# Placement of the first two hidden-tile low-part subtractions in the Vector engine's first feed-forward pass

A Trainium2 kernel in raw Bass, reviewed for correctness before it was run.

## The reference

~~~python
import numpy as np
import jax
import jax.numpy as jnp
from jax import lax
D_MODEL = 1024
BATCH = 1
SEQ = 512
DEPTH = 2
DEC_BATCH = 8
DEC_SEQ = 4
PAST_LEN = 4096
PAGE_SIZE = 128
HG_HEADS = 4
HG_DK = 128
HG_DV = 128
GLA_HEADS = 4
GLA_DK = 64
GLA_DV = 128
GLA_RANK = 16
GLA_GATE_NORM = 16.0
ML_HEADS = 4
ML_DK = 128
ML_DV = 128
N_BRANCH = 3
BRANCH_W = 512
D_FF = 2816
CHUNK = 64
EPS = 1e-6
NEG_BIG = -1e30
_SPLIT_SIZES = (
    HG_HEADS * HG_DK, HG_HEADS * HG_DK, HG_HEADS * HG_DV, HG_HEADS * HG_DV,
    GLA_HEADS * GLA_DK, GLA_HEADS * GLA_DK, GLA_HEADS * GLA_DV, GLA_HEADS * GLA_DV,
    GLA_RANK,
    ML_HEADS * ML_DK, ML_HEADS * ML_DK, ML_HEADS * ML_DV, ML_HEADS * ML_DV,
    ML_HEADS, ML_HEADS,
    N_BRANCH * D_MODEL,
)
D_IN = int(sum(_SPLIT_SIZES))
_SPLIT_IDX = [int(v) for v in np.cumsum(_SPLIT_SIZES)[:-1]]
kernel_name = "hybrid_hgrn2_gla_mlstm_macaron_step"
def rmsnorm(x, g):
    xf = x.astype(jnp.float32)
    y = xf * lax.rsqrt(jnp.mean(xf * xf, axis=-1, keepdims=True) + EPS)
    return (y * g.astype(jnp.float32)).astype(x.dtype)
def head_rmsnorm(o, g):
    return o * lax.rsqrt(jnp.mean(o * o, axis=-1, keepdims=True) + EPS) * g.astype(jnp.float32)
def split_heads(t, h):
    b, l, _ = t.shape
    return t.reshape(b, l, h, -1).transpose(0, 2, 1, 3)
def merge_heads(t):
    b, h, l, d = t.shape
    return t.transpose(0, 2, 1, 3).reshape(b, l, h * d)
def chunk_len(length):
    return CHUNK if length % CHUNK == 0 else length
def to_chunks(t, c):
    b, h, l = t.shape[:3]
    t = t.reshape((b, h, l // c, c) + t.shape[3:])
    return jnp.moveaxis(t, 2, 0)
def from_chunks(t):
    t = jnp.moveaxis(t, 0, 2)
    b, h, n, c = t.shape[:4]
    return t.reshape((b, h, n * c) + t.shape[4:])
def gated_linear_scan(q, k, v, logf, s0):
    c = chunk_len(q.shape[2])
    tri = jnp.tril(jnp.ones((c, c), dtype=bool))
    def step(s, inp):
        qc, kc, vc, gc = inp
        b = jnp.cumsum(gc, axis=2)
        diff = b[:, :, :, None, :] - b[:, :, None, :, :]
        decay = jnp.exp(jnp.where(tri[:, :, None], diff, NEG_BIG))
        att = jnp.einsum('bhtd,bhsd,bhtsd->bhts', qc, kc, decay)
        o = (jnp.einsum('bhts,bhsv->bhtv', att, vc)
             + jnp.einsum('bhtd,bhdv->bhtv', qc * jnp.exp(b), s))
        b_end = b[:, :, -1:, :]
        s_new = (jnp.exp(b_end[:, :, 0, :])[..., None] * s
                 + jnp.einsum('bhsd,bhsv->bhdv', kc * jnp.exp(b_end - b), vc))
        return s_new, o
    s_fin, o = lax.scan(step, s0, (to_chunks(q, c), to_chunks(k, c), to_chunks(v, c), to_chunks(logf, c)))
    return from_chunks(o), s_fin
def mlstm_scan(q, k, v, logi, logf, c0, n0, m0):
    c = chunk_len(q.shape[2])
    tri = jnp.tril(jnp.ones((c, c), dtype=bool))
    def step(carry, inp):
        cst, n, m = carry
        qc, kc, vc, ic, fc = inp
        b = jnp.cumsum(fc, axis=-1)
        log_d = jnp.where(tri, b[..., :, None] - b[..., None, :] + ic[..., None, :], NEG_BIG)
        inter = b + m[..., None]
        m_t = jnp.maximum(inter, jnp.max(log_d, axis=-1))
        d = jnp.exp(log_d - m_t[..., None])
        w_inter = jnp.exp(inter - m_t)
        qk = jnp.einsum('bhtd,bhsd->bhts', qc, kc) * d
        num = (jnp.einsum('bhts,bhsv->bhtv', qk, vc)
               + w_inter[..., None] * jnp.einsum('bhtd,bhdv->bhtv', qc, cst))
        den = jnp.sum(qk, axis=-1) + w_inter * jnp.einsum('bhtd,bhd->bht', qc, n)
        h = num / jnp.maximum(jnp.abs(den), jnp.exp(-m_t))[..., None]
        m_new = m_t[..., -1]
        w_s = jnp.exp(b[..., -1:] - b + ic - m_new[..., None])
        carry_decay = jnp.exp(b[..., -1] + m - m_new)
        c_new = carry_decay[..., None, None] * cst + jnp.einsum('bhs,bhsd,bhsv->bhdv', w_s, kc, vc)
        n_new = carry_decay[..., None] * n + jnp.einsum('bhs,bhsd->bhd', w_s, kc)
        return (c_new, n_new, m_new), h
    (c_f, n_f, m_f), h = lax.scan(
        step, (c0, n0, m0),
        (to_chunks(q, c), to_chunks(k, c), to_chunks(v, c), to_chunks(logi, c), to_chunks(logf, c)))
    return from_chunks(h), c_f, n_f, m_f
def swiglu_half(x, g, w_up, w_down):
    h = rmsnorm(x, g)
    gate, up = jnp.split(h @ w_up, 2, axis=-1)
    return x + 0.5 * ((jax.nn.silu(gate) * up) @ w_down)
def mixer(h, l, lb, p, st):
    dt = h.dtype
    f32 = lambda t: t.astype(jnp.float32)
    s_hg, s_gla, c_ml, n_ml, m_ml = [f32(s) for s in st]
    (hq, hf, hi, hg, gq, gk, gv, gg, glr, mq, mk, mv, mo, mi, mf, mg) = jnp.split(
        h @ p['w_in'][l], _SPLIT_IDX, axis=-1)
    zf = f32(hf)
    f_hg = lb + (1.0 - lb) * jax.nn.sigmoid(zf)
    log_f = jnp.log(f_hg)
    k_hg = (1.0 - lb) * jax.nn.sigmoid(-zf)
    o_hg, s_hg_new = gated_linear_scan(
        split_heads(jax.nn.silu(f32(hq)), HG_HEADS), split_heads(k_hg, HG_HEADS),
        split_heads(f32(hi), HG_HEADS), split_heads(log_f, HG_HEADS), s_hg)
    o_hg = merge_heads(head_rmsnorm(o_hg, p['hgrn_out_norm'][l])) * jax.nn.silu(f32(hg))
    log_a = jax.nn.log_sigmoid(f32(glr @ p['gla_w_gate_lr'][l]) + f32(p['gla_b_gate'][l])) / GLA_GATE_NORM
    o_gla, s_gla_new = gated_linear_scan(
        split_heads(f32(gq) * (GLA_DK ** -0.5), GLA_HEADS), split_heads(f32(gk), GLA_HEADS),
        split_heads(f32(gv), GLA_HEADS), split_heads(log_a, GLA_HEADS), s_gla)
    o_gla = merge_heads(head_rmsnorm(o_gla, p['gla_out_norm'][l])) * jax.nn.silu(f32(gg))
    logi = (f32(mi) + f32(p['mlstm_b_i'][l])).transpose(0, 2, 1)
    logfm = jax.nn.log_sigmoid(f32(mf) + f32(p['mlstm_b_f'][l])).transpose(0, 2, 1)
    h_ml, c_new, n_new, m_new = mlstm_scan(
        split_heads(f32(mq), ML_HEADS), split_heads(f32(mk) * (ML_DK ** -0.5), ML_HEADS),
        split_heads(f32(mv), ML_HEADS), logi, logfm, c_ml, n_ml, m_ml)
    o_ml = merge_heads(head_rmsnorm(h_ml, p['mlstm_out_norm'][l])) * jax.nn.sigmoid(f32(mo))
    b_, l_, _ = h.shape
    branches = jnp.stack([o_hg, o_gla, o_ml], axis=2).astype(dt)
    proj = jnp.einsum('blcw,cwd->blcd', branches, p['w_branch'][l])
    gates = jax.nn.sigmoid(mg).reshape(b_, l_, N_BRANCH, D_MODEL)
    merged = jnp.einsum('blcd,blcd->bld', gates, proj)
    y = merged @ p['w_out'][l]
    return y, (s_hg_new, s_gla_new, c_new, n_new, m_new)
def trunk(x, states, p):
    lb_soft = jax.nn.softmax(p['hgrn_lb_raw'].astype(jnp.float32), axis=0)
    lb_all = jnp.cumsum(lb_soft, axis=0) - lb_soft[0]
    outs = ([], [], [], [], [])
    for l in range(DEPTH):
        x = swiglu_half(x, p['ffn1_norm'][l], p['ffn1_w_up'][l], p['ffn1_w_down'][l])
        y, st = mixer(rmsnorm(x, p['mix_norm'][l]), l, lb_all[l], p, tuple(s[l] for s in states))
        x = x + y
        x = swiglu_half(x, p['ffn2_norm'][l], p['ffn2_w_up'][l], p['ffn2_w_down'][l])
        for acc, s in zip(outs, st):
            acc.append(s)
    return rmsnorm(x, p['final_norm']), tuple(jnp.stack(a) for a in outs)
def setup_inputs(seed: int = 0) -> dict:
    key = jax.random.key(seed)
    ks = jax.random.split(key, 32)
    nrm = lambda k, shape, scale: jax.random.normal(k, shape, jnp.float32) * scale
    gain = lambda k, shape: 1.0 + nrm(k, shape, 0.02)
    hd = (DEPTH, DEC_BATCH)
    return {
        "x_prompt": nrm(ks[0], (BATCH, SEQ, D_MODEL), 1.0),
        "x_sample": nrm(ks[1], (DEC_BATCH, DEC_SEQ, D_MODEL), 1.0),
        "state_hgrn": nrm(ks[2], hd + (HG_HEADS, HG_DK, HG_DV), 0.5),
        "state_gla": nrm(ks[3], hd + (GLA_HEADS, GLA_DK, GLA_DV), 1.0),
        "state_mlstm_C": nrm(ks[4], hd + (ML_HEADS, ML_DK, ML_DV), 0.5),
        "state_mlstm_n": nrm(ks[5], hd + (ML_HEADS, ML_DK), 0.5),
        "state_mlstm_m": nrm(ks[6], hd + (ML_HEADS,), 1.0),
        "ffn1_norm": gain(ks[7], (DEPTH, D_MODEL)),
        "ffn1_w_up": nrm(ks[8], (DEPTH, D_MODEL, 2 * D_FF), D_MODEL ** -0.5),
        "ffn1_w_down": nrm(ks[9], (DEPTH, D_FF, D_MODEL), D_FF ** -0.5),
        "mix_norm": gain(ks[10], (DEPTH, D_MODEL)),
        "w_in": nrm(ks[11], (DEPTH, D_MODEL, D_IN), D_MODEL ** -0.5),
        "hgrn_lb_raw": nrm(ks[12], (DEPTH, HG_HEADS * HG_DK), 0.1),
        "hgrn_out_norm": gain(ks[13], (DEPTH, HG_DV)),
        "gla_w_gate_lr": nrm(ks[14], (DEPTH, GLA_RANK, GLA_HEADS * GLA_DK), GLA_RANK ** -0.5),
        "gla_b_gate": nrm(ks[15], (DEPTH, GLA_HEADS * GLA_DK), 0.1),
        "gla_out_norm": gain(ks[16], (DEPTH, GLA_DV)),
        "mlstm_b_i": nrm(ks[17], (DEPTH, ML_HEADS), 0.1),
        "mlstm_b_f": jnp.linspace(3.0, 6.0, ML_HEADS, dtype=jnp.float32)[None, :] + nrm(ks[18], (DEPTH, ML_HEADS), 0.1),
        "mlstm_out_norm": gain(ks[19], (DEPTH, ML_DV)),
        "w_branch": nrm(ks[20], (DEPTH, N_BRANCH, BRANCH_W, D_MODEL), BRANCH_W ** -0.5),
        "w_out": nrm(ks[21], (DEPTH, D_MODEL, D_MODEL), D_MODEL ** -0.5),
        "ffn2_norm": gain(ks[22], (DEPTH, D_MODEL)),
        "ffn2_w_up": nrm(ks[23], (DEPTH, D_MODEL, 2 * D_FF), D_MODEL ** -0.5),
        "ffn2_w_down": nrm(ks[24], (DEPTH, D_FF, D_MODEL), D_FF ** -0.5),
        "final_norm": gain(ks[25], (D_MODEL,)),
    }
def reference(x_prompt, x_sample, state_hgrn, state_gla, state_mlstm_C, state_mlstm_n, state_mlstm_m,
              ffn1_norm, ffn1_w_up, ffn1_w_down, mix_norm, w_in, hgrn_lb_raw, hgrn_out_norm,
              gla_w_gate_lr, gla_b_gate, gla_out_norm, mlstm_b_i, mlstm_b_f, mlstm_out_norm,
              w_branch, w_out, ffn2_norm, ffn2_w_up, ffn2_w_down, final_norm):
    p = dict(ffn1_norm=ffn1_norm, ffn1_w_up=ffn1_w_up, ffn1_w_down=ffn1_w_down, mix_norm=mix_norm,
             w_in=w_in, hgrn_lb_raw=hgrn_lb_raw, hgrn_out_norm=hgrn_out_norm,
             gla_w_gate_lr=gla_w_gate_lr, gla_b_gate=gla_b_gate, gla_out_norm=gla_out_norm,
             mlstm_b_i=mlstm_b_i, mlstm_b_f=mlstm_b_f, mlstm_out_norm=mlstm_out_norm,
             w_branch=w_branch, w_out=w_out, ffn2_norm=ffn2_norm, ffn2_w_up=ffn2_w_up,
             ffn2_w_down=ffn2_w_down, final_norm=final_norm)
    bp = (DEPTH, BATCH)
    zero_states = (
        jnp.zeros(bp + (HG_HEADS, HG_DK, HG_DV), jnp.float32),
        jnp.zeros(bp + (GLA_HEADS, GLA_DK, GLA_DV), jnp.float32),
        jnp.zeros(bp + (ML_HEADS, ML_DK, ML_DV), jnp.float32),
        jnp.zeros(bp + (ML_HEADS, ML_DK), jnp.float32),
        jnp.zeros(bp + (ML_HEADS,), jnp.float32),
    )
    y_prompt, ps = trunk(x_prompt, zero_states, p)
    y_sample, ss = trunk(x_sample, (state_hgrn, state_gla, state_mlstm_C, state_mlstm_n, state_mlstm_m), p)
    return (y_prompt, y_sample, ps[0], ps[1], ps[2], ps[3], ps[4], ss[0], ss[1], ss[2], ss[3], ss[4])
_drawn_inputs = setup_inputs
def setup_inputs(seed=0):
    import zlib
    import numpy as np
    out = dict(_drawn_inputs(seed))
    spreads = {}
    factors = {'ffn1_norm': 2.777,
     'hgrn_out_norm': 17.89,
     'gla_out_norm': 20.216,
     'mlstm_out_norm': 23.489,
     'ffn2_norm': 5.245,
     'final_norm': 7.84}
    for name, (base, spread) in spreads.items():
        noise = np.random.default_rng([zlib.crc32(name.encode()), seed]).standard_normal(out[name].shape)
        drawn = base * np.exp(spread * noise) if base else spread * noise
        out[name] = jnp.asarray(drawn.astype(out[name].dtype))
    for name, factor in factors.items():
        out[name] = (out[name] * factor).astype(out[name].dtype)
    return out
~~~

## The kernel before

This version passed the check below.

Parts that the change does not touch are left out, as marked.

~~~python
import itertools
import numpy as np
from contextlib import ExitStack
import concourse.bass as bass
from concourse import mybir
F32, F32R, U8 = mybir.dt.float32, mybir.dt.float32r, mybir.dt.uint8
ALU = mybir.AluOpType
ACT = mybir.ActivationFunctionType
P = 128
D_MODEL, D_FF, DEPTH = 1024, 2816, 2
SEQ, DEC_B, DEC_T = 512, 8, 4
SMP = DEC_B * DEC_T
TOK = SEQ + SMP
HALF = TOK // 2
KT = D_MODEL // P
HEADS, CH = 4, 128
NCH = SEQ // CH
LEVELS = 7
S_LEVELS = 2
EPS = 1e-6
ROOT_EPS = 1e-3 * (P // 32) ** 0.5
TINY = 1e-36
HUGE = 1e37
FF_BLOCK = 8
FF_TILES = D_FF // P
FF_LAST = FF_TILES - 2 * FF_BLOCK
FFN_PIECES = 2 * FF_TILES + 3 * KT
HALF_FAST, FAST = FF_TILES // 2 - 1, FF_TILES - 2
EXTRA = 2 * (FAST - HALF_FAST)
FFN_TILES = FFN_PIECES - 2 * FAST
FFN1_T0 = (-EXTRA, 0)
UP_AT = (2, 18, 34)
HALF_AT = (-1, 3, 7)
DOWN_AT = ((4, 12, 20), (10, 26, 40))
FAST_AT = (0, FF_BLOCK - 2, 2 * FF_BLOCK - 2, FAST)
AHEAD = 1
A11, S2, S1, A12, S3, S4, A22 = range(7)
HALF_DVE, HALF_POOL = 4, 3
BY_DVE, BY_POOL = (A11, A12, S3, S4, A22), (S2, S1)
DVE_LO, POOL_LO = len(BY_DVE), len(BY_POOL)
# ... lines 41 to 43 left out
HQ, SMALL, HI, HF, HG, GQ, GK, GG, GV = 0, 4, 5, 9, 13, 17, 19, 21, 25
MIX_TILES = 102
MIX_PIECES = 90
MIX_T0 = MIX_P0 = FFN_TILES
FFN2_T0, FFN2_P0 = MIX_T0 + MIX_TILES, MIX_P0 + MIX_PIECES
TILES, STREAM = FFN2_T0 + FFN_TILES, FFN2_P0 + FFN_TILES
MIX_D0 = FFN_PIECES
FFN2_D0 = MIX_D0 + MIX_PIECES
PIECES = FFN2_D0 + FFN_PIECES
TILE_BASE = [EXTRA + l * TILES for l in range(DEPTH)]
PIECE_BASE = [EXTRA + l * STREAM for l in range(DEPTH)]
SUM_STEPS, THREE_STEPS = 6, 2
SUMS_AT = tuple(range(8, 80, 3))
G0, G1, B2, WO = 29, 62, 86, 94
ONE = 1
RING = 2
RAW = 2
assert TILES % 2 == 0 and STREAM % 2 == 0 and RING == RAW == 2
PG = {"next ffn1": 0, "mix": 8, "ffn2": 16}
P_HN, P_BG, P_BI, P_BF, P_LR = 24, 27, 29, 30, 31
NPAR = P_LR + 256
C_ID, C_DIAG, C_NEG = 0, 128, 256
C_NEGS = C_NEG + 128
C_SEL = C_NEGS + 32
C_BM = C_SEL + 512
NCONST = C_BM + 8
# ... lines 70 to 80 left out
HALVES_BEHIND = (
# ... lines 82 to 105 left out
TILE_LIST = mixer_tiles()
TILE_AT = {x: t for t, x in enumerate(TILE_LIST)}
ML_AT = {t: x[1] for t, x in enumerate(TILE_LIST) if x[0] == "ml"}
GATE_AT = {G0 + m: (0, m) for m in range(KT)}
GATE_AT.update({t: x[1:] for t, x in enumerate(TILE_LIST) if x[0] == "g"})
GATE_TILE = {x: t for t, x in GATE_AT.items()}
def first_use(x):
    return x[0] != "none" and (x[0] != "b" or x[2] % 2 == 0 or x[1:] == (2, KT - 1))
PIECE_AT = list(itertools.accumulate(int(first_use(x)) for x in TILE_LIST))
PIECE_AT = [n - 1 for n in PIECE_AT]
# ... lines 116 to 134 left out
DRAM_AT = {p: dram_of(x) for p, x in zip(PIECE_AT, TILE_LIST) if x[0] != "none"}
SINGLE = {PIECE_AT[TILE_AT["b", 2, m]]: m % 2 for m in (KT - 2, KT - 1)}
# ... lines 137 to 152 left out
ORDER = mixer_order()
STATE_AT = {HG: 0, GQ: 1, GG: 2, GV: 3}
ONE_SIDED = ("tile", "part", "branch", "out", "stab", "exps")
STEP_NO = {s: i for i, s in enumerate([s for s in ORDER if s[0] not in ONE_SIDED])}
NSTEPS = len(STEP_NO)
assert PIECE_AT[-1] == MIX_PIECES - 1 and len(TILE_LIST) == MIX_TILES
NONE_AT = TILE_AT["none",]
# ... lines 160 to 170 left out
def build(nc, wst, xT, par_d, lb_d, const_d, lvm_d, fg_d, st_h, st_g, st_c, st_n, st_m,
          yT, p_h, p_g, p_c, p_n, s_h, s_g, s_c, s_n, s_m, x_keep):
    ctx = ExitStack()
    with ctx:
# ... lines 175 to 260 left out
        SETS = [setA, setB, setA]
# ... lines 262 to 265 left out
        KB = [kbuf[:, :, :], R1[1][:, 2:4, :], R1[2]]
        KTOK = [R1[0], R1[1][:, 0:2, :], kbuf[:, :, :]]
        OB = [R1[0], kbuf[:, :, :], kbuf[:, :, :]]
        OH = [oh[0], oh[1], oh[0]]
        OL = [olo[0], olo[1], olo[0]]
        dps = [ctx.enter_context(nc.psum_tensor(f"dense{i}", [P, 2, 512], F32)) for i in range(2)]
        SA = ctx.enter_context(nc.psum_tensor("SA", [P, 2, 512], F32))
        SB = ctx.enter_context(nc.psum_tensor("SB", [P, 2, 512], F32))
        def sem(name):
            return ctx.enter_context(nc.semaphore(name))
# ... lines 276 to 349 left out
        w_sums = nc.dram_tensor("w_sums", (4, (2 * DEPTH - 1) * FAST, P, 512), F32, kind="Internal").ap()
# ... lines 351 to 569 left out
        def _(pe):
# ... lines 571 to 603 left out
            def ffn(L, t0, p0, norm_no, which):
# ... lines 605 to 610 left out
                def fast(i):
                    n = PAIR0[f] + i
                    h0, h1 = slice(0, HALF), slice(HALF, TOK)
                    T = [[w[which][:, :, j, :] for j in (0, 3, 1, 2)] for w in (Th, Tl)]
# ... lines 615 to 703 left out
            def step(L, s):
# ... lines 705 to 710 left out
                Q, K, V = R0[br], KB[br], R2[br]
# ... lines 712 to 883 left out
        def _(act):
            ch = Chain(act, alink)
            LN_EXP = "natural_log_exp_and_others"
# ... lines 887 to 1296 left out
        def _(dve):
# ... lines 1298 to 1303 left out
            TT, TS, STT = dve.tensor_tensor, dve.tensor_scalar, dve.scalar_tensor_tensor
# ... lines 1305 to 1312 left out
            def ssq_end():
                ch.sync()
                dve.sem_inc(ssq_ready, 1)
            def scaled_lo(dst, hi, m, g, n, his=norm_hi, los=norm_lo):
                dve.wait_ge(his, n * KT + (m + 1))
                STT(dst[:, m, :], X[:, m, :], g, f32(hi[:, m, :]), ALU.mult, ALU.subtract).then_inc(los, 1)
            def mix_norm(L):
                n, g0, rs = L * 3 + 1, PG["mix"], tmp[:, 2, :]
                def h(k):
                    if k > 1:
                        dve.wait_ge(norm_lo, n * KT + (k - 1))
                    STT(tmp[:, k % 2, :], X[:, k, :], par[:, g0 + k:g0 + k + 1], rs,
                        ALU.mult, ALU.mult).then_inc(norm_h, 1)
                def lo(k):
                    dve.wait_ge(norm_hi, n * KT + (k + 1))
                    TT(Hl[:, k, :], tmp[:, k % 2, :], f32(Hh[:, k, :]), ALU.subtract).then_inc(norm_lo, 1)
                def hq_scale(t):
                    g = MIX_T0 + t
                    dve.wait_ge(tile_done, ONE + TILE_BASE[L] + (g + 1))
                    TT(halves(R0[0][:, t, :]), dps[g % 2][:, :, 0:HALF], halves(rs), ALU.mult).then_inc(
                        slot_free[g % 2], 1)
                def hq_gate(t):
                    dve.wait_ge(sig_done, L * 16 + (t + 1))
                    TT(R0[0][:, t, :], R0[0][:, t, :], R1[0][:, t, :], ALU.mult).then_inc(hq_mul, 1)
                dve.wait_ge(rs_ready, n + 1)
                hq_scale(0)
                h(0); h(1); lo(0); h(2); lo(1); h(3); lo(2)
                hq_scale(1)
                h(4); lo(3); h(5); lo(4)
                hq_scale(2)
                h(6); lo(5); h(7); lo(6); lo(7)
                hq_scale(3)
                for t in range(SMALL):
                    hq_gate(t)
                dve.wait_ge(hq_mul, L * SMALL + SMALL)
            def first_lows(f, m):
                for q in {3: (A11,), 4: (A12, S3), 5: (S4, A22)}.get(m, ()):
                    low(f, 0, q)
            def low(f, i, q):
                dve.wait_ge(q_hi, (PAIR0[f] + i) * 7 + (q + 1))
                TT(Sl[:, q, :], slot(q), f32(Sh[:, q, :]), ALU.subtract).then_inc(q_lo, 1)
            def bounds():
                for j in range(4):
                    ch.did(dve.tensor_copy(stack[j * SMP:(j + 1) * SMP, :], ident[0:SMP, 0:SMP]))
                ch.did(dve.memset(own_key, 0.0))
                ch.did(TT(own[0:SMP, :], bmask[0:SMP, 0:4], bmask[0:SMP, 4:8], ALU.add))
                ch.link(TT(pairs, bmask[0:SMP, 0:DEC_B:2], bmask[0:SMP, 1:DEC_B:2], ALU.add))
                ch.link(TT(half_of[0:SMP, :], pairs[:, 0:4:2], pairs[:, 1:4:2], ALU.add))
                for j in range(4):
                    g = slice(j * SMP, (j + 1) * SMP)
                    if j:
                        ch.did(dve.tensor_copy(own[g, :], own[0:SMP, :]))
                        ch.did(dve.tensor_copy(half_of[g, :], half_of[0:SMP, :]))
                    if j % 2 == 0:
                        ch.did(dve.tensor_copy(own_key[g, :], own[0:SMP, :]))
                ch.sync()
                ch.did(dve.tensor_copy(selr[:, 0:HEADS], stack[:, 0:HEADS]))
                ch.did(dve.tensor_copy(selr[64:P, HEADS:2 * HEADS], stack[64:P, 0:HEADS]))
                a, b = lbt[:, 0:4], lbt[:, 4:8]
                ch.link(TT(lbt[:, 16:20], a, b, ALU.max))
                ch.did(TT(lbt[:, 8:12], a, lbt[:, 16:20], ALU.subtract))
                ch.did(TT(lbt[:, 12:16], b, lbt[:, 16:20], ALU.subtract))
                ch.sync()
                dve.sem_inc(const_ready, 1)
                dve.wait_ge(const_ready, 2)
                ch.link(TT(lbt[:, 16:20], lbt[:, 8:12], lbt[:, 12:16], ALU.add))
                ch.link(dve.reciprocal(lbt[:, 16:20], lbt[:, 16:20]))
                ch.did(TT(lbt[:, 8:12], lbt[:, 8:12], lbt[:, 16:20], ALU.mult))
                ch.did(TT(lbt[:, 12:16], lbt[:, 12:16], lbt[:, 16:20], ALU.mult))
                ch.sync()
                ch.link(TT(lbs[:, 1, :], lbt[:, 8:12], lbt[:, 12:16], ALU.add))
                ch.did(TT(lbs[:, 0, :], lbt[:, 8:12], lbt[:, 8:12], ALU.subtract))
                ch.did(TT(lbs[:, 1, :], lbs[:, 1, :], lbt[:, 8:12], ALU.subtract))
                ch.sync()
            def layer_constants(L):
                if L == 0:
                    dve.wait_ge(consts_in, 96)
                    dve.tensor_copy(lvm[:, :].rearrange("p (a b) -> p a b", a=2), kbuf[:, 0:2, 0:448]).then_inc(lvm_done, 1)
                    dve.wait_ge(lvm_done, 1)
                ch.did(dve.tensor_copy(par[:, 0:31].unsqueeze(1), parL[:, L:L + 1, :]))
                ch.sync()
            def layer_bounds(L):
                ch.link(dve.tensor_copy(lbc[:, 0:4].unsqueeze(1), lbs[:, L:L + 1, :]))
                ch.link(TS(lbc[:, 4:8], lbc[:, 0:4], -1.0, 1.0, ALU.mult, ALU.add))
                dve.sem_inc(dve_began, 1)
            def ffn(L, t0, norm_no, which):
                rs = halves(tmp[:, 2, :])
                h0, h1 = slice(0, HALF), slice(HALF, TOK)
                def combined(g, steps=range(4)):
                    base = f * 8 + 4 * g
                    A, B = (tx[:, :, 4 + 2 * g + a, :] for a in range(2))
                    if steps[0] == 0:
                        dve.wait_ge(t_ab, f * 8 + 4 * g + 4)
                        TT(A[:, :, h0], A[:, :, h0], A[:, :, h1], ALU.subtract).then_inc(t_sum, 1)
                        dve.wait_ge(t_sum, base + 1)
                        TT(A[:, :, h1], A[:, :, h1], B[:, :, h1], ALU.subtract).then_inc(t_sum, 1)
                        dve.wait_ge(t_sum, base + 2)
                    if steps[-1] == 3:
                        TT(B[:, :, h1], B[:, :, h1], A[:, :, h0], ALU.add).then_inc(t_sum, 1)
                        dve.wait_ge(t_sum, base + 3)
                        TT(B[:, :, h0], B[:, :, h1], B[:, :, h0], ALU.subtract).then_inc(t_sum, 1)
                def combined_lo(g):
                    dve.wait_ge(t_hi, f * 2 + g + 1)
                    TT(Tl[which][:, 2 * g:2 * g + 2, :, :].rearrange("p k a b -> p k (a b)"),
                       tx[:, :, 4 + 2 * g:6 + 2 * g, :].rearrange("p k a b -> p k (a b)"),
                       f32(Th[which][:, 2 * g:2 * g + 2, :, :]).rearrange("p k a b -> p k (a b)"),
                       ALU.subtract).then_inc(t_lo, 1)
                def gate_scaled(t, j, bank=dps[0]):
                    dve.wait_ge(tile_done, ONE + TILE_BASE[L] + (t0 + 1) + t)
                    TT(halves(tmp[:, 4 + j, :]), bank[:, :, 0:HALF], rs, ALU.mult).then_inc(slot_free[0], 1)
                def gate(f, j):
                    dve.wait_ge(silu_done, f + 1)
                    TT(tmp[:, 4 + j, :], tmp[:, 4 + j, :], tmp[:, 2, :], ALU.mult).then_inc(ffn_gate, 1)
                def value(f, t, j, bank=dps[1]):
                    dve.wait_ge(tile_done, ONE + TILE_BASE[L] + (t0 + 2) + t)
                    dve.wait_ge(ffn_gate, f + 1)
                    TT(halves(tmp[:, j, :]), bank[:, :, 0:HALF], halves(tmp[:, 4 + j, :]),
                       ALU.mult).then_inc(slot_free[1], 1)
                def hidden_lo(f, j, at):
                    dve.wait_ge(ffn_hi, f + 1)
                    TT(Al[:, at, :], tmp[:, j:j + 1, :], f32(Ah[:, at, :]), ALU.subtract).then_inc(ffn_lo, 1)
                def weights(n):
                    dve.wait_ge(pair_in, n * 32 + 32)
                    dve.sem_inc(dve_began, 1)
                    dve.wait_ge(q_lo_pool, ONE + n * HALF_POOL)
                    TT(wsum[:, 0, :], pair[:, 2, :], pair[:, 3, :], ALU.add).then_inc(w_sum, 1)
                    dve.wait_ge(w_sum, n * 4 + 1)
                    TT(wsum[:, 1, :], wsum[:, 0, :], pair[:, 0, :], ALU.add).then_inc(w_sum, 1)
                    TT(pair[:, 2, :], pair[:, 0, :], pair[:, 2, :], ALU.add).then_inc(w_sum, 1)
                    dve.wait_ge(w_sum, n * 4 + 2)
                    TT(wsum[:, 2, :], pair[:, 1, :], wsum[:, 1, :], ALU.add).then_inc(w_sum, 1)
                    for q, src in ((A11, pair[:, 0, :]), (S2, wsum[:, 1, :]), (S1, wsum[:, 0, :]),
                                   (A12, pair[:, 1, :])):
                        dve.wait_ge(q_hi, n * 7 + (q + 1))
                        TT(Sl[:, q, :], src, f32(Sh[:, q, :]), ALU.subtract).then_inc(q_lo, 1)
                def product(n, k):
                    dve.wait_ge(prod_done, 7 + n * 7 + k)
                f = 2 * L + which
                alternate = f == 0
                def products(i, a, b, ahead=True):
                    n = PAIR0[f] + a + i
                    t = L * (2 * FF_TILES) + (which * FF_TILES + 2 + a) + i
                    j = a % 2
                    U, V, G, root = tmp[:, 3, :], tmp[:, j, :], tmp[:, 4 + j, :], tmp[:, 2, :]
                    product(n, 2)
                    dve.wait_ge(prod_copy, n * 2 + 1)
                    TT(U[:, h1], SA[:, 1, h0], U[:, h0], ALU.subtract).then_inc(prod_read, 1)
                    if ahead:
                        low(f, a + i + 1, A11)
                    product(n, 4)
                    TT(G[:, h0], SA[:, 0, h0], root[:, h0], ALU.mult).then_inc(prod_read, 1)
                    if ahead:
                        low(f, a + i + 1, A12)
                    product(n, 5)
                    TT(V[:, h0], SA[:, 1, h0], U[:, h0], ALU.subtract).then_inc(prod_read, 1)
                    dve.wait_ge(prod_copy, n * 2 + 2)
                    dve.wait_ge(prod_read, 5 + n * 5 + 3)
                    TT(V[:, h1], V[:, h0], V[:, h1], ALU.subtract).then_inc(pair_mid, 1)
                    if ahead:
                        low(f, a + i + 1, S3)
                    product(n, 6)
                    TT(U[:, h1], SB[:, 0, h0], U[:, h1], ALU.subtract).then_inc(prod_read, 1)
                    dve.wait_ge(prod_read, 5 + n * 5 + 4)
                    TT(G[:, h1], U[:, h1], root[:, h1], ALU.mult).then_inc(pair_mid, 1)
                    if ahead:
                        low(f, a + i + 1, S4)
                    dve.wait_ge(silu_done, t + 1)
                    TT(G, G, root, ALU.mult).then_inc(ffn_gate, 1)
                    product(n, 7)
                    dve.wait_ge(pair_mid, n * 3 + 1)
                    TT(V[:, h0], V[:, h0], SB[:, 1, h0], ALU.subtract).then_inc(prod_read, 1)
                    dve.wait_ge(prod_read, 5 + n * 5 + 5)
                    dve.wait_ge(ffn_gate, t + 1)
                    TT(V, V, G, ALU.mult).then_inc(pair_mid, 1)
                    if ahead:
                        low(f, a + i + 1, A22)
                    hidden_lo(t, j, hidden_at(i, a, b))
                combined(0)
                dve.wait_ge(rs_ready, norm_no + 1)
                dve.sem_inc(dve_began, 1)
                for b, nf in enumerate((FF_BLOCK, FF_BLOCK, FF_LAST)):
                    f0 = L * (2 * FF_TILES) + (which * FF_TILES + b * FF_BLOCK)
                    if b == 0:
                        gate_scaled(0, 0)
                        combined(1, range(2))
                        if alternate:
                            gate_scaled(2, 1, SA)
                        gate(f0, 0)
                        value(f0, 0, 0)
                        combined(1, range(2, 4))
                        combined_lo(0)
                        if not alternate:
                            gate_scaled(2, 1)
                            combined_lo(1)
                        gate(f0 + 1, 1)
                        value(f0 + 1, 2, 1, SB if alternate else dps[1])
                        if alternate:
                            combined_lo(1)
                            layer_constants(L)
                            weights(HALF_AT[0] + 1)
                        hidden_lo(f0, 0, slice(0, 1))
                        hidden_lo(f0 + 1, 1, slice(1, 2))
                        if which == 0 and not alternate:
                            layer_constants(L)
                    if alternate:
                        def alternating(i, made=False):
                            def at(x):
                                return slice(x, x + 1) if isinstance(x, int) else bass.ds(x, 1)
                            n = HALF_AT[b] + i
                            t = f0 + i * 2
                            if not made:
                                weights(n)
                            gate_scaled(UP_AT[b] + i * 2, 0)
                            gate(t, 0)
                            product(n, 2)
                            dve.wait_ge(prod_copy, n * 2 + 1)
                            TT(tmp[:, 3, h1], SA[:, 1, h0], tmp[:, 3, h0], ALU.subtract).then_inc(prod_read, 1)
                            value(t, UP_AT[b] + i * 2, 0)
                            hidden_lo(t, 0, at(i * 2))
                            product(n, 4)
                            TT(tmp[:, 5, h0], SA[:, 0, h0], tmp[:, 2, h0], ALU.mult).then_inc(prod_read, 1)
                            product(n, 5)
                            TT(tmp[:, 1, h0], SA[:, 1, h0], tmp[:, 3, h0], ALU.subtract).then_inc(prod_read, 1)
                            dve.wait_ge(prod_copy, n * 2 + 2)
                            dve.wait_ge(prod_read, 5 + n * 5 + 3)
                            TT(tmp[:, 1, h1], tmp[:, 1, h0], tmp[:, 1, h1], ALU.subtract).then_inc(pair_mid, 1)
                            product(n, 6)
                            TT(tmp[:, 3, h1], SB[:, 0, h0], tmp[:, 3, h1], ALU.subtract).then_inc(prod_read, 1)
                            dve.wait_ge(prod_read, 5 + n * 5 + 4)
                            TT(tmp[:, 5, h1], tmp[:, 3, h1], tmp[:, 2, h1], ALU.mult).then_inc(pair_mid, 1)
                            dve.wait_ge(silu_done, t + 2)
                            TT(tmp[:, 5, :], tmp[:, 5, :], tmp[:, 2, :], ALU.mult).then_inc(ffn_gate, 1)
                            product(n, 7)
                            dve.wait_ge(pair_mid, n * 3 + 1)
                            TT(tmp[:, 1, h0], tmp[:, 1, h0], SB[:, 1, h0], ALU.subtract).then_inc(prod_read, 1)
                            dve.wait_ge(prod_read, 5 + n * 5 + 5)
                            dve.wait_ge(ffn_gate, t + 2)
                            TT(tmp[:, 1, :], tmp[:, 1, :], tmp[:, 5, :], ALU.mult).then_inc(pair_mid, 1)
                            hidden_lo(t + 1, 1, at(i * 2 + 1))
                        if b == 0:
                            alternating(1, made=True)
                        with dve.Fori(2 if b == 0 else 0, nf // 2) as i:
                            alternating(i)
                    else:
                        with dve.Fori(0, (FAST_AT[b + 1] - FAST_AT[b]) // 2 - (b == 2)) as i:
                            for j in range(2):
                                products(i * 2, FAST_AT[b] + j, b)
                        if b == 2:
                            products(0, FAST - 2, b)
                            products(0, FAST - 1, b, False)
                    if b == 0 and which == 0:
                        if L == 0:
                            bounds()
                        layer_bounds(L)
                    if b < 2:
                        with dve.Fori(0, 2) as i:
                            for j in range(4):
                                dve.wait_ge(tile_done, ONE + TILE_BASE[L] + (t0 + DOWN_AT[alternate][b] + j + 1) + i * 4)
                                xs = X[:, bass.ds(i * 4 + j, 1), :].rearrange("p a (b c) -> p (a b) c", b=2)
                                STT(xs, dps[j % 2][:, :, 0:HALF], 0.5, xs, ALU.mult,
                                    ALU.add).then_inc(slot_free[j % 2], 1)
                ssq_start()
                for m in range(KT):
                    t = t0 + DOWN_AT[alternate][2] + m
                    dve.wait_ge(tile_done, ONE + TILE_BASE[L] + (t + 1))
                    STT(halves(X[:, m, :]), dps[m % 2][:, :, 0:HALF], 0.5, halves(X[:, m, :]), ALU.mult,
                        ALU.add).then_inc(slot_free[m % 2], 1)
                    dve.wait_ge(slot_free[m % 2], ONE + TILE_BASE[L] // 2 + (t // 2 + 1))
                    if m == KT - 1 and not which:
                        square_sum(norm_no + 1, m)
                    if norm_no + 1 == 3 * DEPTH:
                        pass
                    elif which:
                        scaled_lo(Hl, Hh, m, par[:, m:m + 1], norm_no + 1)
                    else:
                        scaled_lo(Ml, Mh, m, par[:, PG["mix"] + m:PG["mix"] + m + 1], L, pre_hi, pre_lo)
                    if m < KT - 1 or (which and norm_no + 1 < 3 * DEPTH):
                        square_sum(norm_no + 1, m)
                    if which and L + 1 < DEPTH:
                        first_lows(f + 1, m)
            def tile(L, t):
                g = MIX_T0 + t
                slot = g % 2
                ps = dps[slot][:, :, 0:HALF]
                free = slot_free[slot]
                silu_no = ([*range(HQ, SMALL), *range(HF, HG), *range(HG, GQ), *range(GG, GV)])
                if t in silu_no:
                    dve.wait_ge(sig_done, L * 16 + (silu_no.index(t) + 1))
                    if t in range(HF, HG):
                        i = t - HF
                        dve.wait_ge(free, ONE + TILE_BASE[L] // 2 + (g // 2 + 1))
                        ch.did(TS(kbuf[:, i, :], kbuf[:, i, :], lbc[:, 4 + i:5 + i], None, ALU.mult))
                        ch.did(TS(R1[0][:, i, :], R1[0][:, i, :], lbc[:, 4 + i:5 + i], lbc[:, i:i + 1],
                                  ALU.mult, ALU.add))
                        return
                    dst = R3[0][:, t - HG, :] if t < GQ else R3[1][:, t - GG, :]
                    TT(halves(dst), ps, halves(tmp[:, t % 2, :]), ALU.mult).then_inc(free, 1)
                elif t == SMALL:
                    dve.wait_ge(tile_done, ONE + TILE_BASE[L] + (g + 1))
                    ch.did(dve.tensor_copy(halves(glr[:, :]), dps[slot][0:16, :, 0:HALF]))
                    ch.did(dve.tensor_copy(halves(rows[0:4, 0, :]), dps[slot][32:36, :, 0:HALF]))
                    ch.did(dve.tensor_copy(halves(rows[0:4, 1, :]), dps[slot][64:68, :, 0:HALF]))
                    ch.sync()
                    dve.sem_inc(free, 1)
                    dve.sem_inc(lr_used, 2)
            def tree(ap, op, width, levels, first=1):
                for l in range(first, levels + 1):
                    bs, hf = 1 << l, 1 << (l - 1)
                    v = ap[:, 0:width].rearrange("p (n b) -> p n b", b=bs)
                    ch.link(TT(v[:, :, hf:bs], v[:, :, hf:bs],
                               v[:, :, hf - 1:hf].to_broadcast([HEADS, width // bs, hf]), op))
            def rows_step(L):
                z = setB
                for i in range(2):
                    bias = par[:, P_BG + i:P_BG + i + 1]
                    bank = (SA, SB)[i][:, :, 0:HALF]
                    ch.did(TS(halves(z[:, i, :]), bank, bias, 0.0, ALU.add, ALU.min))
                ch.sync()
                dve.sem_inc(la_1, 1)
                r = rows
                bf = par[0:4, P_BF:P_BF + 1]
                ch.did(TS(r[0:4, 3, :], r[0:4, 1, :], bf, 0.0, ALU.add, ALU.min))
                dve.wait_ge(la_2, L * 1 + 1)
                ch.did(TT(z[:, 4:6, :], z[:, 0:2, :], z[:, 6:8, :], ALU.subtract))
                ch.sync()
                dve.sem_inc(la_3, 1)
                for e in range(2):
                    q = setB[64 * (1 - e):64 * (1 - e) + 64, e:4:2, :]
                    ch.did(dve.memset(q, 0.0))
            def stabiliser(L):
                r = rows
                bi = par[0:4, P_BI:P_BI + 1]
                ch.sync()
                dve.wait_ge(row_y, L + 1)
                ch.link(TT(r[0:4, 1, :], r[0:4, 3, :], r[0:4, 2, :], ALU.subtract))
                tree(r[0:4, 1, :], ALU.add, TOK, S_LEVELS)
                tree(r[0:4, 1, :], ALU.add, SEQ, LEVELS, S_LEVELS + 1)
                ch.link(STT(r[0:4, 4, :], r[0:4, 0, :], bi, r[0:4, 1, :], ALU.add, ALU.subtract))
                ch.link(dve.tensor_copy(r[0:4, 2, :], r[0:4, 4, :]))
                tree(r[0:4, 2, :], ALU.max, TOK, S_LEVELS)
                tree(r[0:4, 2, :], ALU.max, SEQ, LEVELS, S_LEVELS + 1)
                ch.link(dve.memset(mch[:, 0:1], 0.0))
                for c in range(NCH):
                    cs, e = slice(c * CH, (c + 1) * CH), (c + 1) * CH - 1
                    ch.link(TS(r[0:4, 2, cs], r[0:4, 2, cs], mch[:, c:c + 1], None, ALU.max))
                    ch.did(TT(mch[:, c + 1:c + 2], r[0:4, 2, e:e + 1], r[0:4, 1, e:e + 1], ALU.add))
                    ch.sync()
                dve.wait_ge(m_in, L * 32 + 32)
                sv = [r[0:4, i, SEQ:TOK].rearrange("p (b t) -> p b t", t=DEC_T) for i in range(6)]
                m0b = m0[:, :].unsqueeze(2).to_broadcast([HEADS, DEC_B, DEC_T])
                ch.link(TT(sv[2], sv[2], m0b, ALU.max))
                ch.did(TT(mO[:, 1:].unsqueeze(2), sv[2][:, :, 3:4], sv[1][:, :, 3:4], ALU.add))
                ch.did(dve.tensor_copy(mO[:, 0:1], mch[:, NCH:NCH + 1]))
                ch.did(TT(r[0:4, 3, :], r[0:4, 1, :], r[0:4, 2, :], ALU.add))
                ch.sync()
                for c in range(NCH):
                    cs, e = slice(c * CH, (c + 1) * CH), (c + 1) * CH - 1
                    ch.did(TS(r[0:4, 1, cs], r[0:4, 2, cs], -1.0, mch[:, c:c + 1], ALU.mult, ALU.add))
                    ch.did(TS(r[0:4, 0, cs], r[0:4, 4, cs], r[0:4, 2, e:e + 1], None, ALU.subtract))
                ch.did(TT(sv[1], m0b, sv[2], ALU.subtract))
                ch.did(TT(sv[0], sv[4], sv[2][:, :, 3:4].to_broadcast([HEADS, DEC_B, DEC_T]), ALU.subtract))
                ch.link(TS(wparts[0:4, :], r[0:4, 2, :], -1.0, None, ALU.mult))
                ch.did(STT(wparts[32:36, :], r[0:4, 2, :], -1.0, f32(wparts[0:4, :]), ALU.mult, ALU.subtract))
                ch.sync()
                dve.sem_inc(row_x, 1)
            def qkt_update(br, l):
                w = TOK if l <= S_LEVELS else SEQ
                bs, hf = 1 << l, 1 << (l - 1)
                def bl(ap):
                    return ap[:, :, 0:w].rearrange("p h (n b) -> p h n b", b=bs)
                T = R1[br] if br == 0 else R1[1][:, 0:2, :]
                for e in range(1 if br == 0 else 2):
                    n, ps, hs = (P, slice(0, P), slice(0, 4)) if br == 0 else (64, slice(64 * e, 64 * e + 64),
                                                                              slice(e, 4, 2))
                    q, t = bl(R0[br][ps, hs, :]), bl(T[ps])
                    ch.did(TT(q[:, :, :, hf:bs], q[:, :, :, hf:bs],
                              t[:, :, :, 0:1].to_broadcast([n, t.shape[1], w // bs, hf]), ALU.mult))
                k, t = bl(KB[br]), bl(T)
                ch.did(TT(k[:, :, :, 0:hf], k[:, :, :, 0:hf],
                          t[:, :, :, hf:hf + 1].to_broadcast([P, t.shape[1], w // bs, hf]), ALU.mult))
                ch.sync()
                t = bl(T)
                ch.did(TT(t[:, :, :, 0], t[:, :, :, 0], t[:, :, :, hf], ALU.mult))
                ch.sync()
            def own_queries(br, h):
                ch.did(dve.tensor_copy(qm[:, :].rearrange("p (b t) -> p b t", b=DEC_B)[:, :, 0:DEC_T],
                                       R0[br][:, h, SEQ:TOK].rearrange("p (b t) -> p b t", t=DEC_T)))
            def step(L, s):
                kind, br, h = s
                no = L * NSTEPS + STEP_NO[s]
                Q, K, V, Tk, O = R0[br], KB[br], R2[br], KTOK[br], OB[br]
                nt = 2 if br == 1 else 4
                dve.wait_ge(pe_step, ONE + no + 1)
                ch.sync()
                if kind == "rows":
                    rows_step(L)
                elif kind == "v":
                    if (br, h) == (0, 0):
                        ch.did(dve.memset(qm[:, :], 0.0))
                    dve.wait_ge(v_hi, L * 18 + (br * 2 + h) * 3 + 3)
                    hi = vst[0:SMP, 2 * h:2 * h + 2, :].rearrange("p a b -> p (a b)")
                    for g in (slice(SMP, 2 * SMP), slice(3 * SMP, P)):
                        ch.did(TT(vst[g, 2 * h:2 * h + 2, :].rearrange("p a b -> p (a b)"),
                                  SB[0:SMP, 0, 0:2 * P], f32(hi), ALU.subtract))
                elif kind == "cols":
                    ch.did(dve.tensor_copy(colG[:, :], SA[:, 0, 0:16]))
                    ch.did(dve.tensor_copy(colW[:, :], SA[:, 0, 32:48]))
                    ch.did(dve.tensor_copy(colS[:, 0:4], SA[:, 1, 0:4]))
                    for e in range(2):
                        ch.did(TS(colK[:, 4 * e:4 * e + 4], SA[:, 1, 32:36], half_of[:, e:e + 1], None, ALU.mult))
                    ch.did(dve.tensor_copy(nS[:, :], SB[:, 0, 0:SMP]))
                    ch.did(TT(wparts[96:100, :], rows[0:4, 1, :], f32(row_hi[0:4, :]), ALU.subtract))
                elif kind == "d":
                    a = attQ[:, 2 * h:2 * h + 2, :].rearrange("p h (c t) -> p h c t", t=CH)
                    ch.did(TT(a, SA[:, :, :].rearrange("p h (c t) -> p h c t", t=CH),
                              ident.unsqueeze(1).unsqueeze(1).to_broadcast([P, 2, NCH, CH]), ALU.mult))
                    if h == 0:
                        ch.did(TT(attS,
# ... lines 1731 to 1739 left out
                elif kind == "lv":
# ... lines 1741 to 1760 left out
                    if h == LEVELS:
                        T = R1[br][:, 0:nt, :]
# ... lines 1763 to 1804 left out
                elif kind == "un":
                    U = SA[:, 0, 0:16].rearrange("p (h c) -> p h c", c=4)
# ... lines 1807 to 1937 left out
def weight_stream(a):
    out = np.zeros((DEPTH, PIECES, P, 8, P), np.float32)
    for l in range(DEPTH):
# ... lines 1941 to 1944 left out
        def ffn(up, down):
            nonlocal n
            up, down = _tiles(up), _tiles(down)
            for f0, nf in ((0, FF_BLOCK), (FF_BLOCK, FF_BLOCK), (2 * FF_BLOCK, FF_LAST)):
                for f in range(f0, f0 + nf):
                    put(up[:, f]); n += 1
                    put(up[:, FF_TILES + f]); n += 1
                for m in range(KT):
                    put(down[f0:f0 + nf, m]); n += 1
        ffn(a["ffn1_w_up"][l], a["ffn1_w_down"][l])
        w = a["w_in"][l]
# ... lines 1956 to 2002 left out
def kernel(**inputs):
# ... lines 2004 to 2035 left out
    args = [nc.dram_tensor(k, v.shape, mybir.dt.from_np(v.dtype), kind="ExternalInput").ap() for k, v in arrays.items()]
# ... lines 2037 to 2042 left out
    args += [nc.dram_tensor(k, s, F32, kind="ExternalOutput").ap() for k, s in outs.items()]
    args.append(nc.dram_tensor("x_keep", (P, KT, TOK), F32, kind="Internal").ap())
# ... lines 2045 to 2054 left out
~~~

## The change

In the first feed-forward pass (`alternate`), the Vector engine used to wait for the rounded hidden tiles of the first two features before starting the first alternating step. The change keeps that order for the other passes. In the alternating pass it postpones the two `hidden_lo` subtractions into the `made=True` step, after the first product has been combined out of PSUM and before `value` takes over `tmp[:, 0, :]`. The gate scaling and the first PSUM read then no longer queue behind the two hidden tiles, so TensorE gets its banks back earlier.

~~~diff
--- before.py
+++ after.py
@@ -1509,10 +1509,11 @@
                         if alternate:
                             combined_lo(1)
                             layer_constants(L)
                             weights(HALF_AT[0] + 1)
-                        hidden_lo(f0, 0, slice(0, 1))
-                        hidden_lo(f0 + 1, 1, slice(1, 2))
+                        else:
+                            hidden_lo(f0, 0, slice(0, 1))
+                            hidden_lo(f0 + 1, 1, slice(1, 2))
                         if which == 0 and not alternate:
                             layer_constants(L)
                     if alternate:
                         def alternating(i, made=False):
@@ -1526,8 +1527,11 @@
                             gate(t, 0)
                             product(n, 2)
                             dve.wait_ge(prod_copy, n * 2 + 1)
                             TT(tmp[:, 3, h1], SA[:, 1, h0], tmp[:, 3, h0], ALU.subtract).then_inc(prod_read, 1)
+                            if made:
+                                hidden_lo(f0, 0, slice(0, 1))
+                                hidden_lo(f0 + 1, 1, slice(1, 2))
                             value(t, UP_AT[b] + i * 2, 0)
                             hidden_lo(t, 0, at(i * 2))
                             product(n, 4)
                             TT(tmp[:, 5, h0], SA[:, 0, h0], tmp[:, 2, h0], ALU.mult).then_inc(prod_read, 1)
~~~

## The check

The check is the build for the chip, then a run in the instruction-level simulator with its race detector on. The run must end, and the outputs must be finite and agree with the reference within bounds. The ways it can end:

A. it passes
B. a data race: two accesses to the same memory (SBUF, PSUM or DRAM) that nothing orders, a PSUM bank conflict among them
C. a semaphore race: a wait that different increments can meet, or an increment or clear that is not ordered with a wait and can change what the wait sees
D. deadlock or hang: instructions wait on each other for ever, whether the build finds the cycle, the simulator stops, or the run times out
E. NaN or inf turns up in an output or on the way
F. wrong values: finite, but they differ from the reference by more than the check allows
G. a read of memory that was never written or still holds another tile's data, or an access out of bounds
H. the build refuses the kernel: no space, an operand or instruction that the hardware rules do not allow, or a check of the builder such as low-precision accumulation
I. the chip stops the program with an error

## The review, before the run

**Scope.** `made=True` occurs once: `alternating(1, made=True)` with b = 0, L = 0 and which = 0. There n = HALF_AT[0] + 1 = 0 and t = f0 + 2. The other three passes take the `else:` and are unchanged.

**Counts.** The two moved calls still run once each, before `hidden_lo(t, 0, ...)`. `ffn_lo` therefore passes through the same values in the same feature order. `ffn_hi` waits stay f0+1, f0+2, f0+3. `prod_read`, `slot_free`, `ffn_gate` and `pair_mid` totals are unchanged. Safe.

**Indices and build.** Slices 0:1 and 1:2 of `Al` and `Ah` are the same as before. `f0` is a Python value captured at b = 0. Nothing new is allocated, and the arithmetic is identical. Safe.

**Deadlock.** `gate_scaled(4, 0)`, `gate`, `product(0, 2)` and `prod_copy` ≥ 1 now precede the two subtractions. The weight split for n = 0 (`weights(0)`) and `combined_lo(1)` are already issued, so TensorE has its operands. A hang needs ScalarE to wait on `ffn_lo` before the first silu or before the first product copy. That code is not shown, but nothing visible asks for it.

**`tmp[:, 0, :]`, the least trusted place.** After the change the sequence is:
- `hidden_lo(f0, 0, ...)` reads `tmp[:, 0, :]`.
- `hidden_lo(f0 + 1, 1, ...)` reads `tmp[:, 1, :]`.
- `value(t, 4, 0)` writes all of `tmp[:, 0, :]`.

The waits between that read and that write are these:
- `ffn_hi` ≥ f0+2 concerns the rounding of feature f0+1.
- `tile_done` concerns an up-projection tile, which does not depend on `ffn_lo`.
- `ffn_gate` ≥ t+1 comes from `gate(t, 0)`, which is issued before the subtraction.

None of them shows that the first subtraction has finished reading. Only issue order on the Vector engine remains.

The old order did have an edge. `gate_scaled` followed the subtractions and incremented `slot_free[0]`. Silu works on that tile, `gate` waited on `silu_done`, and `value` waited on `ffn_gate`.

This kernel consistently guards a read followed by an overwrite on the same engine:
- `h(k)` in `mix_norm` waits `norm_lo` ≥ n*KT + (k-1) before reusing `tmp[:, k % 2, :]`.
- `combined` waits `t_sum` ≥ base+1 before overwriting `A[:, :, h1]`, although that subtraction does not use the first result.
- `products` waits `pair_mid` ≥ n*3+1 before rewriting `V[:, h0]`.

Those waits suggest that the detector does not accept issue order. Here the matching wait on `ffn_lo` ≥ f0+1 is missing.

**`tmp[:, 1, :]`.** ScalarE appears to copy a product into `tmp[:, 1, h1]`, signalled by `prod_copy` = 2. Previously the silu wait on `gate_scaled` implied that `hidden_lo(f0 + 1, 1)` was done. Now `gate_scaled` and the first `prod_read` both come before that read. Unless ScalarE waits on `ffn_lo`, or rounds feature t before that copy, this is a second unordered pair. The Vector write `tmp[:, 1, h0]` is covered: it follows `ffn_hi` ≥ t+1, which depends on `value(t)`.

**`tmp[:, 4, :]` and `tmp[:, 3, :]`.** The moved subtractions touch neither tile. `gate_scaled(4, 0)` follows the last reader, `value(f0, 0, 0)`, through the `t_sum` and `w_sum` waits. Safe.

**PSUM.** SA[:, 1] is read before the moved work, with its `prod_read` increment unchanged. The subtractions use SBUF only. No new bank conflict.

**Numerics and uninitialised reads.** `ffn_hi` still gates each `Ah` read. If issue order holds in execution, values are unchanged.

The likely first report is a race on `tmp`, between a moved subtraction's read and a following write.

A 23%, B 63%, C 2%, D 8%, E 1%, F 2%, G 0.5%, H 0.5%, I 0%.

Forecast: B

## The result

The version failed with a data race.

~~~text
RaceCondition: Single-core race (core 0)
WRITE(tmp_67) without proper synchronization with prior op READ(tmp_67) which is DVE instruction #51, but this WRITE is only synchronized with DVE instructions through #49.
Prior Instruction I-31105 : DVE TensorTensor wait:S[ffn_hi]>=1 out=[dt.float32r@Al_117_set:[[4352, 128], [1, 544]]] in=[dt.float32@tmp_67_set:[[3264, 128], [1, 544]], dt.float32@Ah_116_set:[[4352, 128], [1, 544]]] op=AluOpType.subtract  update:S[ffn_lo]++1
Current Instruction I-31110 : DVE TensorTensor wait:S[ffn_gate]>=3 out=[dt.float32@tmp_67_set:[[3264, 128], [1, 544]]] in=[dt.float32@dense1_set:[[1024, 128], [512, 2], [1, 272]], dt.float32@tmp_67_set+2176:[[3264, 128], [1, 544]]] op=AluOpType.mult  update:S[slot_free1]++1
~~~

## The repair

A later version passed the same check. Against the failing version:

~~~diff
--- before.py
+++ after.py
@@ -1525,18 +1525,19 @@
                                 weights(n)
                             gate_scaled(UP_AT[b] + i * 2, 0)
                             gate(t, 0)
                             product(n, 2)
                             dve.wait_ge(prod_copy, n * 2 + 1)
                             TT(tmp[:, 3, h1], SA[:, 1, h0], tmp[:, 3, h0], ALU.subtract).then_inc(prod_read, 1)
                             if made:
                                 hidden_lo(f0, 0, slice(0, 1))
                                 hidden_lo(f0 + 1, 1, slice(1, 2))
+                                dve.wait_ge(ffn_lo, f0 + 2)
                             value(t, UP_AT[b] + i * 2, 0)
                             hidden_lo(t, 0, at(i * 2))
                             product(n, 4)
                             TT(tmp[:, 5, h0], SA[:, 0, h0], tmp[:, 2, h0], ALU.mult).then_inc(prod_read, 1)
                             product(n, 5)
                             TT(tmp[:, 1, h0], SA[:, 1, h0], tmp[:, 3, h0], ALU.subtract).then_inc(prod_read, 1)
                             dve.wait_ge(prod_copy, n * 2 + 2)
                             dve.wait_ge(prod_read, 5 + n * 5 + 3)
                             TT(tmp[:, 1, h1], tmp[:, 1, h0], tmp[:, 1, h1], ALU.subtract).then_inc(pair_mid, 1)
~~~

## Why

The reported pair is the first moved subtraction and `value` in the `made=True` step.

**Identifying the pair.** With L = 0, which = 0 and b = 0, `f0` is 0, and `alternating(1, made=True)` has t = 2. The prior instruction waits `S[ffn_hi]>=1` and reads `tmp` at offset 0 over 544 columns. That is `hidden_lo(f0, 0, slice(0, 1))`, since `TOK` is 512 + 32 = 544. The current instruction waits `S[ffn_gate]>=3`, reads `dense1` and `tmp_67_set+2176`, and writes `tmp` at offset 0. Since 2176 is 4 × 544, it reads `tmp[:, 4, :]` and writes `tmp[:, 0, :]`. That is `value(t, UP_AT[b] + i * 2, 0)`.

**Why the wait is too weak.** `ffn_gate` rises once in `gate(f0, 0)`, once in `gate(f0 + 1, 1)` and a third time in `gate(t, 0)`. The wait in `value` therefore proves that `gate(t, 0)` and the Vector instructions before it are complete. In the failing order the tensor operations are:
- `gate(t, 0)`
- the subtraction into `tmp[:, 3, h1]`
- `hidden_lo(f0, 0, ...)`
- `hidden_lo(f0 + 1, 1, ...)`
- `value`

If the message's numbers count these operations and not the bare waits, they are #49, #50, #51, #52 and #53. That matches a read at #51 and synchronisation "through #49". The other waits before the write, `ffn_hi` and `tile_done`, did not raise that horizon.

**Why the earlier version passed.** Both subtractions stood before `alternating(1, made=True)`, so they came ahead of `gate(t, 0)`. The same `ffn_gate` wait then covered them. No wait was deleted. The reads were moved past the increment that had been covering them. The ordinary loop trips keep their protection: `hidden_lo(t, 0, ...)` and `hidden_lo(t + 1, 1, ...)` of one trip precede the next trip's `gate`, and `value` waits on that gate.

**The repair.** Its single added line is `dve.wait_ge(ffn_lo, f0 + 2)`, placed after both subtractions and before `value`. Each `hidden_lo` ends in `.then_inc(ffn_lo, 1)`, and these are the first two calls, so the level 2 is reached when both have completed. This is a true completion wait on the readers, so it supplies the missing order and does not hide the report. The postponement is kept, because the gate scaling and the first product read still run ahead of the subtractions.

The level `f0 + 2` covers the reads of both `tmp[:, 0, :]` and `tmp[:, 1, :]`. For the reported pair alone, `f0 + 1` should be enough (not run). Moving the subtractions back before `alternating(1, made=True)` restores the version that passed, at the price of the original waiting.

**What is not settled.** The run stopped at the first report. Whether the product copy into `tmp[:, 1, h1]` would have been a second unordered pair is not shown. The code that writes that half is left out, and the repaired version passed. Whether the change saves time is also not shown.

## On a chip

Nothing shown demonstrates harm for the reported pair: it is a read followed by an overwrite on one in-order engine, with another Vector operation between them. The Trainium skill, "VectorE: DVE Perf Modes", measures stale data for a same-engine read after a write and says one intervening Vector operation removes it, but it measures no write after a read across two instructions. Harm looks unlikely, and the objection may be the checker's alone; no chip run settles it.

## The review in hindsight

The review was right in letter and in place. The deciding step was to list the waits between the moved read and the write of `tmp[:, 0, :]`, and to ask of each where its increment stands in issue order: "`ffn_gate` ≥ t+1 comes from `gate(t, 0)`, which is issued before the subtraction." The message says the same with its "#51" against "#49". The comparison with `h(k)` and `combined`, which wait before overwriting on the same engine, correctly indicated that issue order alone would not satisfy the detector.

One step was longer than needed. The review explained the old protection by a chain through `slot_free[0]`, the silu and `silu_done`. Part of that chain runs through ScalarE code that is left out, and it is not needed: `gate(t, 0)` is itself a Vector instruction that used to follow the subtractions, so its own `ffn_gate` increment covered them. The shorter account also shows at once why the other loop trips are safe.

The second suspicion, about `tmp[:, 1, :]`, was neither confirmed nor refuted by the run.

## What to carry to other kernels

When an instruction is moved later in one engine's stream, find the increment that used to stand after it and covered it, and check whether the move has carried it past that increment. Unchanged waits and unchanged counts do not show that the order is unchanged. For each buffer the moved instruction reads, find the next writer and ask which instruction its wait proves complete; if that one precedes the read, wait on the reader's own semaphore.
